# A change to a kernel

A Trainium2 kernel in raw Bass. Each change is traced through the code before it is run; then its result is given, and at the end why.

## The inputs

From the reference program:

~~~python
D_MODEL = 2048
BATCH = 1
SEQ = 256
DEPTH = 1
ATT_HEADS = 16
ATT_KV_HEADS = 2
HEAD_DIM = 64
ATT_WIDTH = ATT_HEADS * HEAD_DIM
KV_WIDTH = ATT_KV_HEADS * HEAD_DIM
GROUP = ATT_HEADS // ATT_KV_HEADS
WINDOW = 128
BLOCK = 128
ROT_DIM = HEAD_DIM // 4
ROPE_THETA = 500000.0
HG_HEADS = 8
HG_EXPAND = 128
HG_HEAD_V = 128
HG_F_WIDTH = HG_HEADS * HG_EXPAND
HG_V_WIDTH = HG_HEADS * HG_HEAD_V
CHUNK = 64
N_LB = DEPTH + 1
FFN_HIDDEN = ((8 * D_MODEL // 3 + 255) // 256) * 256
N_MOD = 6
IN_COLS = ATT_WIDTH + 2 * KV_WIDTH + 2 * HG_F_WIDTH + 2 * HG_V_WIDTH + 2 * D_MODEL
EPS = 1e-6
MIX_WIDTH = D_MODEL
HEAD_DIM_2 = 128
ATTN_WIDTH = MIX_WIDTH // 2
ATTN_HEADS = ATTN_WIDTH // HEAD_DIM_2
POOL_WIDTH = MIX_WIDTH - ATTN_WIDTH
POOL_WINDOWS = (2, 4, 8, 16)
POOL_GROUPS = len(POOL_WINDOWS)
POOL_GROUP_WIDTH = POOL_WIDTH // POOL_GROUPS
IN_WIDTH = 3 * ATTN_WIDTH + POOL_WIDTH
MOBA_BLOCK = 256
MOBA_TOPK = 3
Q_CHUNK = 64
REL_BUCKETS = 32
REL_MAX_DIST = 1024
NEG = -1e30
def setup_inputs(seed=0):
    out = dict(first_inputs(seed))
    for name, value in second_inputs(seed + 1).items():
        if name != "x":
            out[name + "_2"] = value
    return out
def setup_inputs(seed=0):
    import zlib
    import numpy as np
    out = dict(_drawn_inputs(seed))
    spreads = {}
    factors = {'attn_sinks': 2.972,
     'hg_lower_bounds': 3.87,
     'hg_norm': 3.149,
     'attn_norm_g_2': 5.415,
     'q_norm_g_2': 8.0,
     'k_norm_g_2': 8.0,
     'ffn_norm_g_2': 4.986,
     'conv_b_2': 8.0}
    for name, (base, spread) in spreads.items():
        noise = np.random.default_rng([zlib.crc32(name.encode()), seed]).standard_normal(out[name].shape)
        drawn = base * np.exp(spread * noise) if base else spread * noise
        out[name] = __import__('jax').numpy.asarray(drawn.astype(out[name].dtype))
    for name, factor in factors.items():
        out[name] = (out[name] * factor).astype(out[name].dtype)
    return out
~~~

## The kernel

This version passes the check below. Parts that the changes do not touch are left out, as marked.

~~~python
import math
import numpy as np
import concourse.bass as bass
from concourse import mybir
from contextlib import ExitStack
F32 = mybir.dt.float32
R32 = mybir.dt.float32r
BF16 = mybir.dt.bfloat16
I32 = mybir.dt.int32
ALU = mybir.AluOpType
ACT = mybir.ActivationFunctionType
AX = mybir.AxisListType
ds = bass.ds
P = 128
S = 256
D = 2048
DT = D // P
# ... lines 18 to 20 left out
HGH = 8
# ... lines 22 to 31 left out
KC = 4
CW = 256
# ... lines 34 to 39 stand in the diff
for _name, _w in (("c", DT), ("b_ada", 6 * DT), ("g_pre_mix", DT), ("g_post_mix", DT), ("g_pre_ffn", DT),
                  ("g_post_ffn", DT), ("sinks", HEADS1), ("lb0", HGH), ("lb1", HGH), ("hg_norm", 1),
                  ("attn_norm_g_2", DT), ("q_norm_g_2", 1), ("k_norm_g_2", 1), ("pool_scale_2", 8),
                  ("ffn_norm_g_2", DT), ("conv_w_2", 3 * 2 * HIDT), ("conv_b_2", 2 * HIDT)):
    PAR[_name] = (_n, _n + _w)
    _n += _w
NPAR = _n
CON = {}
# ... lines 48 to 103 left out
class Job:
    def __init__(self, name, iters, groups, ada=()):
        self.name, self.iters, self.groups, self.ada = name, iters, groups, list(ada)
        self.chunks = [g[2] // KC for g in groups]
        self.offs = [sum(self.chunks[:n]) for n in range(len(groups))]
# ... lines 109 to 120 stand in the diff
    with ctx:
        base = (nc.sbuf_base + 31) // 32 * 32
        ctx.enter_context(nc.sbuf_tensor("arena", [P, (nc.sbuf_usable_end - base - 64) // 4], F32))
        limit = nc.sbuf_usable_end
        cursor = [base]
        def place(name, shape, dt=F32, at=None):
            size = int(np.prod(shape[1:])) * (2 if dt == BF16 else 4)
            start = cursor[0] if at is None else at
            if at is None:
                cursor[0] = start + (size + 31) // 32 * 32
            assert start + size <= limit, (name, start + size - limit)
            return nc.alloc_sbuf_tensor_at(name, shape, dt, offset=start)
        par = place("par", [P, NPAR])
        con = place("con", [P, NCON])
        ones = place("ones", [P, P])
        ones_r = place("ones_r", [P, 2], R32)
# ... lines 137 to 143 stand in the diff
        rstd = place("rstd", [P, S])
        lnv = place("lnv", [P, S])
        raw = place("raw", [P, RING, KC, CW])
        w_hi = place("w_hi", [P, RING, KC, CW], R32)
        w_lo = place("w_lo", [P, RING, KC, CW], R32)
        half = place("half", [P, 2, 2, CW])
        X = place("X", [P, DT, 2 * S], R32)
        mx, mx1, negm, den, es = [place(n, [P, 2, 4]) for n in ("mx", "mx1", "negm", "den", "es")]
        lbc = place("lbc", [P, 6, HGH])
        REG = cursor[0]
        KB = 1024
# ... lines 155 to 160 left out
        proj = place("proj", [P, NP1, S], at=REG)
        QA, KA, VA, QH, FH, IH, GH = 0, 8, 9, 10, 18, 26, 34
        T0 = REG + NP1 * KB
        T1 = T0 + 31 * KB
# ... lines 165 to 174 left out
            ("cosk", [P, S], F32), ("sink_", [P, S], F32), ("cosq", [P, S], F32), ("sinq", [P, S], F32),
            ("kr", [P, S], F32), ("qr", [P, 2, S], F32))
# ... lines 177 to 184 stand in the diff
            ("hg_k", [P, S], F32), ("hg_v", [P, S], F32), ("v_rows", [P, 2, P], F32), ("s_ab", [P, 2, P], F32),
            ("s_c", [P, P], F32), ("p_c", [P, P], F32), ("r_c", [P, P], F32))
        u_a = place("u_a", [P, 2, CW], at=T0 + 29 * KB)
        hg_l = lnv
        masked = place("masked", [P, 8, P], at=T0)
        hsq = place("hsq", [P, 8, S], at=T0)
        hrs = place("hrs", [P, 8, S], at=T0 + 8 * KB)
# ... lines 192 to 201 stand in the diff
        sq = place("sq", [P, DT, S], at=REG + 48 * KB)
        sq_mix = place("sq_mix", [P, DT, S], at=REG)
        sq_ffn = place("sq_ffn", [P, DT, S], at=REG + 56 * KB)
        (t_g, sg, t_u, fullf) = seq(REG + 48 * KB, *[(n, [P, 2, CW], F32) for n in ("t_g", "sg", "t_u", "fullf")])
# ... lines 206 to 223 left out
        pss = ctx.enter_context(nc.psum_tensor("pss", [P, 4, 512], F32))
        def sem(name):
            return ctx.enter_context(nc.semaphore(name))
        landed = [sem(f"landed{n}") for n in range(RING)]
        raw_used = sem("raw_used")
        hi_ready = sem("hi_ready")
        pe_chunk = sem("pe_chunk")
        half_ready = sem("half_ready")
        ps_free = sem("ps_free")
# ... lines 233 to 239 stand in the diff
        dve_chain = sem("dve_chain")
        act_chain = sem("act_chain")
        act_parted, sp_parted, pool_parted = sem("act_parted"), sem("sp_parted"), sem("pool_parted")
        gate_ready, full_ready, fhi_ready, opnd_ready = sem("gate_ready"), sem("full_ready"), sem("fhi_ready"), sem("opnd_ready")
        sq_ready, ss_ready, rs_ready, nrm_full, nrm_hi, nrm_out = [sem(n) for n in
            ("sq_ready", "ss_ready", "rs_ready", "nrm_full", "nrm_hi", "nrm_out")]
        y_ready = sem("y_ready")
        out_done = sem("out_done")
        S1 = {n: sem("a1_" + n) for n in ("trig", "tab", "swap", "kr", "dup", "dupo", "vt", "vo", "qswap", "qr",
                                          "s", "mx", "e", "es", "pn", "pt", "pto", "pv", "hi", "lo", "kv_now", "step")}
        SH = {n: sem("hg_" + n) for n in ("act", "prep", "ln", "cp", "d", "exp", "pr", "vt", "vo", "sa", "sb", "ma", "mb",
                                          "sc", "sco", "o", "oo", "sq", "ss", "rs", "full", "hi", "lo", "lbm", "lbe")}
        S2 = {n: sem("a2_" + n) for n in ("sq", "ss", "rs", "qk", "vt", "vo", "row", "rowo", "dr", "hk", "s", "mx", "e",
                                          "pn", "pt", "pto", "pv", "ao", "hi", "lo", "mix", "mixp", "step", "pw", "pwm", "pfu", "phi", "plo")}
        gate_half, level_ld = sem("gate_half"), sem("level_ld")
        local, hl, mul_done, add_done, cmid = [sem(n) for n in ("dve_local", "hg_local", "mul_done", "add_done", "cmid")]
        SC = {n: sem("cv_" + n) for n in ("zero", "aff", "acc")}
        def col(i, c0, step):
            return c0 + i * step
        def wide(W, k0, kt, c0, step=0):
# ... lines 260 to 274 stand in the diff
            Job("up1b", 10, [wide(w_ffn_in, 0, DT, 12 * CW, CW), wide(w_ffn_in, 0, DT, HID + 12 * CW, CW)]),
            Job("dn1b", 2, [wide(w_ffn_out, 24, 20, n * CW, 4 * CW) for n in range(4)]),
            Job("in2", 4, [wide(w_in2, 0, DT, 0, 2 * CW), wide(w_in2, 0, DT, CW, 2 * CW)]),
            Job("in2v", 2, [wide(w_in2, 0, DT, 8 * CW, 2 * CW), wide(w_in2, 0, DT, 9 * CW, 2 * CW)]),
# ... lines 279 to 285 left out
        ADA_FIRST = 4
        r, h, G, m = RING, 0, 0, ADA_FIRST
        for n, j in enumerate(jobs):
# ... lines 289 to 305 stand in the diff
                return j, i, q
            if not final:
                return j, i + 1, q - j.n
            return (j.next, 0, q - j.n) if j.next is not None else None
        def half_slot(j, q):
# ... lines 311 to 322 stand in the diff
            return 2 * ((j.G0 + g) % 2)
# ... lines 324 to 329 left out
        def w_src(j, i, q):
            g, c = j.where[q]
            W, k0, kt, c0, step = j.groups[g]
            return W[:, k0 + c * KC:k0 + (c + 1) * KC, ds(c0 + i * step, CW)]
        def is_static(v):
            return isinstance(v, int)
        def is_first(v):
            return is_static(v) and v == 0
        def turns(eng, n, body):
            body(0)
            if n == 2:
                body(1)
            elif n > 2:
                with eng.Fori(1, n) as i:
                    body(i)
        def all_turns(eng, j, body, peel=False):
            if peel and j.iters > 2:
                body(j, 0, False)
                with eng.Fori(1, j.iters - 1) as i:
                    body(j, i, False)
            elif j.iters == 2:
                body(j, 0, False)
            elif j.iters > 2:
                with eng.Fori(0, j.iters - 1) as i:
                    body(j, i, False)
            body(j, j.iters - 1, True)
# ... lines 356 to 362 left out
        def runs(name):
            return name in RUN
# ... lines 365 to 368 left out
        def pooled(eng, step, g, pads):
# ... lines 370 to 374 left out
            src, dst, width = a, b, 1
            for _ in range(g + 1):
                step(eng.tensor_tensor(dst[:, :, 2 * width - 1:], src[:, :, 2 * width - 1:],
                                       src[:, :, width - 1:PW - width], ALU.add))
                src, dst, width = dst, (c if dst is b else b), 2 * width
# ... lines 380 to 383 left out
        def P_(name, a=0, b=None):
            lo, hi = PAR[name]
            return par[:, lo + a:(hi if b is None else lo + b)]
        def C_(name, a=0, b=None):
            lo, hi = CON[name]
            return con[:, lo + a:(hi if b is None else lo + b)]
        @block.sync
        def _(sp):
            sp.dma_start(par[:, :], params).then_inc(par_in, 16)
            ada_v = w_ada.rearrange("(k p) n -> p k n", p=P)
            def first_weights(q):
                sp.dma_start(raw[:, q, :, :], w_src(jobs[0], 0, q)).then_inc(landed[q], 16)
            for n in range(ADA_FIRST * DT):
                m, k, s = FIRST_BLOCKS[n // DT], n % DT, n % STAGES
                if n >= STAGES:
                    sp.wait_ge(stage_used, n - STAGES + 1)
                sp.dma_start(stage[s][:, :], ada_v[:, k, m * ADA_CB:(m + 1) * ADA_CB]).then_inc(staged[s], 16)
                if n == 5:
                    sp.dma_start(x1[:, :, :], xT.rearrange("(t p) s -> p t s", p=P)).then_inc(x_in, 16)
                if n == 9:
                    sp.dma_start(con[:, :], cons).then_inc(con_in, 16)
                if live and n in (2 * DT + 2, 2 * DT + 6):
# ... lines 406 to 428 stand in the diff
            return bass.AP(tensor=h, offset=0, ap=[[1, P], [HANKEL_W, HEADS2], [1, S]])
# ... lines 430 to 463 stand in the diff
                pool.dma_start(hank_dram.ap(), bias_row[0:HEADS2, :]).then_inc(S2["dr"], 16)
# ... lines 465 to 468 left out
                pool.wait_ge(level_ld, 32)
# ... lines 470 to 485 left out
        def _(act):
# ... lines 487 to 491 left out
            def apart():
                act.sem_inc(act_parted, 1)
            def split_first(*qs):
                for q in qs:
                    act.wait_ge(landed[q], 16)
                    nc.scalar.activation(w_hi[:, q, :, :], raw[:, q, :, :], ACT.Copy).then_inc(hi_ready, 1)
            def take_half(j, i, g):
# ... lines 499 to 502 left out
                nc.scalar.activation(half[:, b // 2, :, :], psg[:, b:b + 2, CW:2 * CW], ACT.Copy).then_inc(half_ready, 1)
            def job(j, after=None, side=None, funcs=None):
                if funcs:
                    act.preload_act_table(funcs)
                def turn(j, i, final):
# ... lines 508 to 517 stand in the diff
                        if p in j.ends:
                            g = j.ends[p]
                            take_half(j, i, g)
                            if after:
                                after(i, g)
                all_turns(act, j, turn)
# ... lines 524 to 535 left out
            def early_squares(sqb, stored):
                def after(i, g):
# ... lines 538 to 592 left out
            if runs("hg"):
# ... lines 594 to 622 left out
                def after(i, g):
# ... lines 624 to 630 left out
            if runs("m1"):
# ... lines 632 to 660 left out
                def after(i, g):
# ... lines 662 to 675 left out
            if runs("m2"):
                def after(i, g):
# ... lines 678 to 686 left out
            def swiglu_after(j, tb, sb, fb, k0):
                def after(i, g):
# ... lines 689 to 696 left out
            def conv_after(j, k0):
                def after(i, g):
# ... lines 699 to 730 left out
            if runs("in2"):
# ... lines 732 to 777 left out
                nc.scalar.activation(X[:, 8:16, 0:S], pful[:, :, :], ACT.Copy).then_inc(S2["phi"], 1)
# ... lines 779 to 789 left out
        def _(dve):
# ... lines 791 to 800 left out
            def split_first(*qs):
                for q in qs:
                    dve.wait_ge(hi_ready, q + 1)
                    nc.vector.tensor_tensor(w_lo[:, q, :, :], raw[:, q, :, :], w_hi[:, q, :, :].bitcast(F32),
                                            ALU.subtract).then_inc(raw_used, 1)
            def take_sum(j, i, g, dst):
# ... lines 807 to 845 stand in the diff
                            g = j.ends[p]
                            take_sum(j, i, g, dest(i, g))
                            if after:
# ... lines 849 to 855 stand in the diff
            def norm_operand(src, fullb, A, B):
# ... lines 857 to 877 left out
            nc.vector.memset(eps_col[:, 1:2], TINY).then_inc(SH["mb"], 1)
            nc.vector.memset(ones[:, :], 1.0).then_inc(ones_set, 1)
            dve.wait_ge(ones_set, 1)
            nc.vector.tensor_copy(ones_r[:, :], ones[:, 0:2]).then_inc(ones_set, 1)
            dve.wait_ge(par_in, 16)
            def first_block(n, between={}):
                for k in range(DT):
# ... lines 885 to 891 left out
                    ck, acc = P_("c", k, k + 1), first_acc[:, n % 2, :]
# ... lines 893 to 902 left out
                nc.vector.tensor_tensor(mod[:, m * 8:m * 8 + 8], pss[:, 3, 496:512:2], P_("b_ada", m * 8, m * 8 + 8), ALU.add
                                        ).then_inc(ada_out, 1)
# ... lines 905 to 985 left out
            if runs("hg"):
                SN = 7
                sn = [0]
                def side(b, p, final):
# ... lines 990 to 996 left out
                    if p == 1:
# ... lines 998 to 1002 left out
                        nc.vector.tensor_tensor(qr[:, :, :], q_cos[:, :, :], q_sin[:, :, :], ALU.add).then_inc(S1["qr"], 1)
                    if p == 5:
# ... lines 1005 to 1009 left out
                        nc.vector.tensor_tensor(es[:, :, :], negm[:, :, :], mid(sk, 2), ALU.add).then_inc(S1["mx"], 1)
# ... lines 1011 to 1017 left out
                    if p == 15:
                        dve.wait_ge(S1["hi"], b + 1)
                        nc.vector.tensor_tensor(attn_x[:, ds(2 * b, 2), S:2 * S], pss[:, 0, :].rearrange("p (a s) -> p a s", a=2),
                                                attn_x[:, ds(2 * b, 2), 0:S].bitcast(F32), ALU.subtract).then_inc(S1["lo"], 1)
                        assert sn[0] == SN, sn
                def after(i, g):
                    if g == 1:
                        dve.wait_ge(SH["act"], 3 * i + 2)
                        for a in range(2):
                            t = proj[:, ds(2 * i + FH + a, 1), :]
# ... lines 1028 to 1034 stand in the diff
                cum = decay[:, 6, :]
                PER = 4
                k = [0]
                def side(i, p, final):
# ... lines 1039 to 1045 left out
                    if q == 0:
# ... lines 1047 to 1058 left out
                        nc.vector.tensor_tensor(decay[:, 7, :].rearrange("p (n m) -> p n m", m=CH),
                                                cc[:, :, CH - 1:CH].broadcast_to((P, S // CH, CH)), cc,
                                                ALU.subtract).then_inc(SH["d"], 1)
# ... lines 1062 to 1084 left out
                def after(i, g):
# ... lines 1086 to 1100 left out
                nc.vector.tensor_tensor(hgrn_x[:, :, S:2 * S], hfull[:, :, :], hgrn_x[:, :, 0:S].bitcast(F32), ALU.subtract
                                        ).then_inc(SH["lo"], 1)
            if runs("m2"):
                dve.wait_ge(mul_done, 8)
                def after(i, g):
# ... lines 1106 to 1109 left out
                    dve.wait_ge(ps_free, sums_done(J["m2"], i, g))
                    nc.vector.tensor_tensor(u_h[:, :, :], u_h[:, :, :], t_h[:, :, :], ALU.mult).then_inc(mul_done, 1)
                    dve.wait_ge(mul_done, n + 9)
                    nc.vector.tensor_tensor(full[:, :, :], u_h[:, :, :], proj[:, ds(2 * n, 2), :], ALU.add).then_inc(full_ready, 1)
                    dve.wait_ge(fhi_ready, n + 1)
                    nc.vector.tensor_tensor(merged[:, ds(2 * n, 2), S:2 * S], full[:, :, :],
                                            merged[:, ds(2 * n, 2), 0:S].bitcast(F32), ALU.subtract).then_inc(opnd_ready, 1)
                job(J["m2"], lambda i, g: (u_h if g % 2 else t_h)[:, :, :], after)
            def residual(dst, coefs, k, first):
                rsn[0] += 1
                dve.wait_ge(rs_ready, rsn[0])
                for q in range(4):
                    t = slice(4 * q, 4 * q + 4)
                    here(nc.vector.tensor_tensor(y[:, t, :], y[:, t, :], mid(rstd[:, :], 4), ALU.mult))
                    for a in range(4):
                        n = 4 * q + a
                        ins = nc.vector.scalar_tensor_tensor(x_res[:, n, :], y[:, n, :], coefs[:, n:n + 1], x_res[:, n, :],
                                                             ALU.mult, ALU.add)
                    ins.then_inc(y_ready, 1)
                dve.wait_ge(y_ready, 4 * k)
# ... lines 1130 to 1137 stand in the diff
                residual(x_res, coef[:, 2, :], 1, True)
                rsn[0] += 1
                norm_operand(x_res, sq, coef[:, 1, :], M(3))
            def swiglu(j, k0, g0):
                def after(i, g):
                    if g == 1:
# ... lines 1144 to 1147 left out
                        nc.vector.tensor_tensor(hid[:, ds(2 * i, 2), S:2 * S], fullf[:, :, :],
                                                hid[:, ds(2 * i, 2), 0:S].bitcast(F32), ALU.subtract).then_inc(opnd_ready, 1)
                return after
            def add_y(j, dst):
                def after(i, g):
                    dve.wait_ge(ps_free, sums_done(j, i, g))
                    d = dst[:, ds(2 * (len(j.groups) * i + g), 2), :]
                    nc.vector.tensor_tensor(d, d, t_g[:, :, :], ALU.add).then_inc(add_done, 1)
                    dve.wait_ge(add_done, addn[j.name] + i * len(j.groups) + g + 1)
                return after
# ... lines 1158 to 1164 stand in the diff
                job(J["dn1b"], lambda i, g: t_g[:, :, :], add_y(J["dn1b"], y))
                residual(x_res, coef[:, 3, :], 2, False)
# ... lines 1167 to 1215 left out
            def conv(j, k0, f0, g0):
                def after(i, g):
# ... lines 1218 to 1230 left out
                    ins.then_inc(SC["acc"], 1)
                    if g == 1:
                        dve.wait_ge(gate_ready, g0 + i + 1)
                        dve.wait_ge(SC["acc"], 2 * (k0 + i) + 2)
                        nc.vector.tensor_tensor(cful[:, :, :], cacc[:, 1, :, :], csg[:, :, :], ALU.mult).then_inc(full_ready, 1)
                        dve.wait_ge(fhi_ready, f0 + i + 1)
                        nc.vector.tensor_tensor(hid[:, ds(2 * i, 2), S:2 * S], cful[:, :, :],
                                                hid[:, ds(2 * i, 2), 0:S].bitcast(F32), ALU.subtract).then_inc(opnd_ready, 1)
                return after
            if runs("up2a"):
# ... lines 1241 to 1246 left out
                for q in range(4):
                    t = slice(4 * q, 4 * q + 4)
                    nc.vector.tensor_tensor(x_res[:, t, :], x_res[:, t, :], y[:, t, :], ALU.add).then_inc(y_ready, 1)
        @block.tensor
# ... lines 1251 to 1263 stand in the diff
                        b, kt, x, s = bank_of(j, g), j.groups[g][2], xs(g), half_slot(j, p)
                        if c == 0 and group_no(j, 0, g) > 0:
                            pe.wait_ge(ps_free, sums_done(j, i, g) - 2)
                        if ready and is_first(i):
                            ready(g, c)
                        pe.wait_ge(raw_used, landing_of(j, i, p) + 1)
                        for k in range(KC):
                            kk = c * KC + k
                            for t in range(2):
                                hi = w_hi[:, s, k, t * P:(t + 1) * P]
                                lo = w_lo[:, s, k, t * P:(t + 1) * P]
                                o = psg[:, b + t, :]
                                if kk < kt - 1:
                                    mm(o, hi, x[:, kk, :], kk == 0, False)
                                    ins = mm(o[:, 0:S], lo, x[:, kk, 0:S], False, False)
                                else:
                                    mm(o[:, 0:S], lo, x[:, kk, 0:S], False, False)
                                    ins = mm(o, hi, x[:, kk, :], False, True)
                        ins.then_inc(pe_chunk, 1)
# ... lines 1283 to 1296 stand in the diff
                    if i == 1 and p == j.n // 2:
                        norm_sum(sqb, (0, 1))
                    if i == 1 and p == j.n - 2:
                        norm_sum(sqb, (2,))
                return side
# ... lines 1302 to 1312 left out
            def x_ready():
                k = nop[0]
                nop[0] += 1
                def ready(g, c):
# ... lines 1317 to 1320 left out
            def first_ada(n):
                pe.wait_ge(stage_used, (n + 1) * DT)
                if n:
                    pe.wait_ge(ada_out, n)
# ... lines 1325 to 1353 left out
            if runs("hg"):
                pe.wait_ge(S1["dupo"], 1)
                pe.wait_ge(S1["vo"], 1)
                def side(b, p):
# ... lines 1358 to 1360 left out
                    if p == 4:
                        pe.wait_ge(ada_out, b + J["hg"].m0)
                        pe.wait_ge(S1["lo"], b + 1)
# ... lines 1364 to 1379 left out
                    if p == 13:
                        pe.wait_ge(S1["pto"], b + 1)
                        for hh in range(4):
                            r0 = HD1 * (hh % 2)
                            o = pss[r0:r0 + HD1, 0, (hh // 2) * S:(hh // 2 + 1) * S]
                            v0, v1 = (v_now[:, a, :] for a in range(2))
                            mm(o[:, 0:P], v0, probs_t[:, hh, 0:P])
# ... lines 1387 to 1393 stand in the diff
                def side(i, p):
                    h, q = 2 * i + p // 6, p % 6
                    if q == 1:
                        pe.wait_ge(SH["cp"], 2 * h + 2)
                        pe.wait_ge(SH["oo"], h + 1)
                        for a in range(2):
# ... lines 1400 to 1405 stand in the diff
                            c = slice(a * P, (a + 1) * P)
# ... lines 1407 to 1410 left out
                    if q == 5:
                        pe.wait_ge(SH["ma"], h + 1)
                        mm(pss[:, 0, 0:P], r_c[:, :], p_c[:, :]).then_inc(SH["sc"], 1)
                        pe.wait_ge(SH["sco"], h + 1)
                        pe.wait_ge(SH["mb"], h + 2)
                        mm(pss[:, 2, 0:P], v_rows[:, 0, :], s_ab[:, 0, :])
                        mm(pss[:, 2, P:S], v_rows[:, 0, :], s_c[:, :], True, False)
# ... lines 1418 to 1423 stand in the diff
                ins.then_inc(SH["ss"], 1)
            if runs("m2"):
                def ready(g, c):
                    if (g, c) == (1, 0):
                        pe.wait_ge(SH["lo"], 1)
                job(J["m2"], lambda g: hgrn_x if g % 2 else X, ready)
            def operand_ready(k0):
                def ready(g, c):
                    if g == 0:
                        pe.wait_ge(opnd_ready, k0 + 2 * c + 2)
# ... lines 1434 to 1447 stand in the diff
                pe.wait_ge(rs_ready, nrm[0])
                norm_sum(sq)
            if runs("in2"):
                job(J["in2"], lambda g: X, x_ready())
                def side(i, p):
                    if p == 0 and i == 0:
                        pe.wait_ge(misc_in, 48)
                        mm(pss[0:HEADS2, 0, 0:S], relb[0:BUCKETS, :], hot[0:BUCKETS, :]).then_inc(S2["row"], 1)
# ... lines 1456 to 1521 left out
            if runs("out2"):
                def ready(g, c):
# ... lines 1524 to 1534 left out
def kernel(**inputs):
# ... lines 1536 to 1551 left out
    con, hot, level_mask, inv_count = constants()
# ... lines 1553 to 1561 left out
    ins = {}
# ... lines 1563 to 1570 left out
~~~

## The check

Each version is built for the chip and then run in the instruction-level simulator with its race detector on. The run must end, and the outputs must be finite and agree with the reference within bounds. A version can fail by a data race, a semaphore race, a deadlock, NaN or inf, wrong values, a read of memory that it has not written, or a refusal by the build. The simulator fills memory that was never written with NaN and refuses most reads of bytes that still belong to an earlier tile.

## Change 1, to the kernel above

~~~diff
--- before.py
+++ after.py
@@ -34,6 +34,8 @@
 RING = 4
 ADA_CB = 1024
 STAGES = 12
+GATE_CB = 512
+GATE_RING = 4
 FIRST_BLOCKS = (2, 0, 3, 1)
 PAR = {}
 _n = 0
@@ -109,12 +111,7 @@
         self.n = sum(self.chunks)
         self.where = [(g, c) for g in range(len(groups)) for c in range(self.chunks[g])]
         self.ends = {self.offs[g] + self.chunks[g] - 1: g for g in range(len(groups))}
-        self.per = self.n + len(self.ada)
-        self.at = [p + sum(a < p for a in self.ada) for p in range(self.n)]
-        assert iters == 1 or (self.per % RING == 0 and self.n % RING == 0 and len(groups) % 2 == 0)
-    def ada_at(self, k):
-        p = self.ada[k]
-        return self.at[p] + 1 + (k - self.ada.index(p))
+        assert iters == 1 or (self.n % RING == 0 and len(groups) % 2 == 0)
 def two_block_kernel(nc, xT, params, cons, level_in, count_in, hot_in, rel_bias, pos, w_ada, w_in, w_attn, w_hgrn, w_out,
                      w_ffn_in, w_ffn_out, w_in2, pool_w, w_out2, w_up, w_down, out, stop_after=None):
     ctx = ExitStack()
@@ -137,7 +134,8 @@
         ident_bf = place("ident_bf", [P, P], BF16)
         band_bf = place("band_bf", [P, 3 * P], BF16)
         level_mask = place("level_mask", [P, 8 * P])
-        inv_count = place("inv_count", [P, 4 * S], at=cursor[0] - 8 * P * 4)
+        LEVEL_AT = cursor[0] - 8 * P * 4
+        inv_count = place("inv_count", [P, 4 * S], at=LEVEL_AT)
         mod = place("mod", [P, 6 * DT])
         coef = place("coef", [P, 4, DT])
         eps_col = place("eps_col", [P, 2])
@@ -177,8 +175,6 @@
         (q_cos, q_sin) = seq(T0, ("q_cos", [P, 2, S], F32), ("q_sin", [P, 2, S], F32))
         (probs, probs_t) = seq(T0 + 14 * KB, ("probs", [P, 4, 3 * P], F32), ("probs_t", [P, 4, 3 * P], F32))
         (kd_now, v_now) = seq(T0 + 26 * KB, ("kd_now", [P, S], F32), ("v_now", [P, 2, HD1], F32))
-        ada_acc2 = place("ada_acc2", [P, 2, ADA_CB], at=T1 + 16 * KB)
-        ada_hl2 = place("ada_hl2", [P, 2, ADA_CB], R32, at=T1 + 16 * KB)
         (kd4, v4) = seq(T1 + 24 * KB, ("kd4", [P, 4, S], F32), ("v4", [P, 4, 2, HD1], F32))
         (decay, Pq, Rk, hg_q, hg_k, hg_v, v_rows, s_ab, s_c, p_c, r_c) = seq(
             T0, ("decay", [P, 8, S], F32), ("Pq", [P, 7, S], F32), ("Rk", [P, 7, S], F32), ("hg_q", [P, S], F32),
@@ -192,10 +188,14 @@
         hfull = place("hfull", [P, 8, S], at=T0 + 16 * KB)
         merged = place("merged", [P, DT, 2 * S], R32, at=T0)
         (t_h, u_h, full) = seq(REG + 16 * KB, *[(n, [P, 2, CW], F32) for n in ("t_h", "u_h", "full")])
-        ada_acc3 = place("ada_acc3", [P, 2, ADA_CB], at=REG + 24 * KB)
-        ada_hl3 = place("ada_hl3", [P, 2, ADA_CB], R32, at=REG + 24 * KB)
-        ada_acc4 = place("ada_acc4", [P, 2, ADA_CB], at=REG + 62 * KB)
-        ada_hl4 = place("ada_hl4", [P, 2, ADA_CB], R32, at=REG + 62 * KB)
+        def gate_ring(name, acc, *slots):
+            return (place(f"gate_acc_{name}", [P, GATE_CB], at=acc),
+                    [place(f"gate_w_{name}{n}", [P, GATE_CB], at=at) for n, at in enumerate(slots)])
+        in_mix = gate_ring("mix", T1 + 16 * KB, *[T1 + n * KB for n in (18, 20, 22, 30)])
+        in_m2 = gate_ring("m2", REG + 22 * KB, REG + 24 * KB, T1 + 32 * KB, LEVEL_AT, LEVEL_AT + 2 * KB)
+        in_out = gate_ring("out", REG + 24 * KB, *[REG + n * KB for n in (26, 28, 30, 32)])
+        in_dn = gate_ring("dn", REG + 64 * KB, *[REG + n * KB for n in (66, 68, 70, 72)])
+        GATES = {"hg": in_mix, "m1": in_mix, "m2": in_m2, "out": in_out, "dn1a": in_dn}
         x_res = place("x_res", [P, DT, S], at=REG + 90 * KB)
         y = place("y", [P, DT, S], at=REG + 74 * KB)
         hid = place("hid", [P, 24, 2 * S], R32, at=REG)
@@ -233,7 +233,8 @@
         par_in, con_in, x_in, misc_in = sem("par_in"), sem("con_in"), sem("x_in"), sem("misc_in")
         ones_set = sem("ones_set")
         x_back = sem("x_back")
-        ada_pair, ada_half, ada_split = sem("ada_pair"), sem("ada_half"), sem("ada_split")
+        gate_in = [sem(f"gate_in{n}") for n in range(GATE_RING)]
+        gate_used = sem("gate_used")
         ada_mm, ada_out = sem("ada_mm"), sem("ada_out")
         staged = [sem(f"staged{n}") for n in range(STAGES)]
         stage_used, mod_ready = sem("stage_used"), sem("mod_ready")
@@ -260,15 +261,15 @@
             return (W.rearrange("(k p) n -> p k n", p=P), k0, kt, c0, step)
         GATE_A, GATE_H = NP1 * P, NP1 * P + D
         def spread(n):
-            return [3 + k * (n - 3) // DT for k in range(DT)]
+            return [4 + k * (n - 5) // DT for k in range(DT)]
         jobs = [
             Job("kv", 1, [wide(w_in, 0, DT, KA * P)]),
             Job("qa", 2, [wide(w_in, 0, DT, 0, 2 * CW), wide(w_in, 0, DT, CW, 2 * CW)]),
             Job("hg", 4, [wide(w_in, 0, DT, t * P, CW) for t in (QH, FH, IH, GH)], spread(16)),
             Job("m1", 4, [wide(w_in, 0, DT, GATE_A, 2 * CW), wide(w_attn, 0, 8, 0, 2 * CW),
-                          wide(w_in, 0, DT, GATE_A + CW, 2 * CW), wide(w_attn, 0, 8, CW, 2 * CW)]),
+                          wide(w_in, 0, DT, GATE_A + CW, 2 * CW), wide(w_attn, 0, 8, CW, 2 * CW)], spread(12)),
             Job("m2", 4, [wide(w_in, 0, DT, GATE_H, 2 * CW), wide(w_hgrn, 0, 8, 0, 2 * CW),
-                          wide(w_in, 0, DT, GATE_H + CW, 2 * CW), wide(w_hgrn, 0, 8, CW, 2 * CW)]),
+                          wide(w_in, 0, DT, GATE_H + CW, 2 * CW), wide(w_hgrn, 0, 8, CW, 2 * CW)], spread(12)),
             Job("out", 2, [wide(w_out, 0, DT, n * CW, 4 * CW) for n in range(4)], spread(16)),
             Job("up1a", 12, [wide(w_ffn_in, 0, DT, 0, CW), wide(w_ffn_in, 0, DT, HID, CW)]),
             Job("dn1a", 2, [wide(w_ffn_out, 0, 24, n * CW, 4 * CW) for n in range(4)], spread(24)),
@@ -289,17 +290,19 @@
             j.r0, j.h0, j.G0, j.m0 = r, h, G, m
             j.next = jobs[n + 1] if n + 1 < len(jobs) else None
             j.prev = jobs[n - 1] if n else None
-            r += j.iters * j.per
+            r += j.iters * j.n
             h += j.iters * j.n
             G += j.iters * len(j.groups)
+            j.a0 = (m - ADA_FIRST) * DT
             m += j.iters if j.ada else 0
         J = {j.name: j for j in jobs}
+        GATE_FIRST = ADA_FIRST * (ADA_CB - GATE_CB)
         def landing(j, i, k):
-            return j.r0 + i * j.per + k
+            return j.r0 + i * j.n + k
         def slot_of(j, k):
             return (j.r0 + k) % RING
         def landed_at(j, i, k):
-            return 16 * ((j.r0 + k) // RING + 1) + i * (16 * j.per // RING)
+            return 16 * ((j.r0 + k) // RING + 1) + i * (16 * j.n // RING)
         def ahead(j, i, p, final):
             q = p + RING
             if q < j.n:
@@ -311,12 +314,12 @@
             return (j.h0 + q) % RING
         def landing_of(j, i, q):
             if q >= RING:
-                return landing(j, i, j.at[q - RING])
+                return landing(j, i, q - RING)
             if not is_first(i):
-                return landing(j, i - 1, j.at[j.n - RING + q])
+                return landing(j, i - 1, j.n - RING + q)
             if j.prev is None:
                 return q
-            return landing(j.prev, j.prev.iters - 1, j.prev.at[j.prev.n - RING + q])
+            return landing(j.prev, j.prev.iters - 1, j.prev.n - RING + q)
         def group_no(j, i, g):
             return j.G0 + i * len(j.groups) + g
         def bank_of(j, g):
@@ -406,23 +409,34 @@
                     first_weights(0 if n == 2 * DT + 2 else 1)
             for q in (2, 3) if live else ():
                 first_weights(q)
-            def load(j, i, k, src, flat_=False):
+            def load(j, i, k, src):
                 s = slot_of(j, k)
                 sp.wait_ge(raw_used, landing(j, i, k) - RING + 1)
                 if not is_static(i):
                     sp.sem_inc(sp_parted, 1)
-                dst = raw[:, s, :, :].rearrange("p k n -> p (k n)") if flat_ else raw[:, s, :, :]
-                sp.dma_start(dst, src).then_inc(landed[s], 16)
+                sp.dma_start(raw[:, s, :, :], src).then_inc(landed[s], 16)
+            def load_gate(j, i, k):
+                s = k % GATE_RING
+                if not (is_first(i) and j.a0 + k < GATE_RING):
+                    sp.wait_ge(gate_used, j.a0 + i * DT + k - GATE_RING + 1)
+                if not is_static(i):
+                    sp.sem_inc(sp_parted, 1)
+                sp.dma_start(GATES[j.name][1][s][:, :], ada_v[:, k, ds((j.m0 + i) * GATE_CB + GATE_FIRST, GATE_CB)]
+                             ).then_inc(gate_in[s], 16)
             def job_turn(j, i, final):
+                if is_first(i) and j.name == "m2":
+                    sp.wait_ge(SH["mb"], HGH + 1)
+                if is_first(i) and j.name == "out":
+                    sp.wait_ge(SH["lo"], 1)
                 for p in range(j.n):
                     nxt = ahead(j, i, p, final)
                     if nxt:
-                        load(j, i, j.at[p], w_src(*nxt))
-                    for k, a in enumerate(j.ada):
-                        if a == p:
-                            load(j, i, j.ada_at(k), ada_v[:, k, ds((j.m0 + i) * ADA_CB, ADA_CB)], True)
+                        load(j, i, p, w_src(*nxt))
+                    for k in range(len(j.ada)):
+                        if p == (j.ada[k - GATE_RING] if k >= GATE_RING else 0):
+                            load_gate(j, i, k)
             for j in live:
-                all_turns(sp, j, job_turn)
+                all_turns(sp, j, job_turn, bool(j.ada))
         def bcast_rows(a):
             return bass.AP(tensor=a.tensor, offset=a.offset, ap=[[0, P], [1, S]])
         def shifted_rows(h):
@@ -430,34 +444,15 @@
         @block.gpsimd
         def _(pool):
             pool.dma_start(pos_i[:, :], bcast_rows(pos)).then_inc(misc_in, 16)
-            def ada_pairs(acc, hl_, m, used):
-                pool.wait_ge(raw_used, used)
-                nc.gpsimd.tensor_tensor(acc[:, 0, :], acc[:, 0, :], acc[:, 1, :], ALU.add).then_inc(ada_pair, 1)
-                pool.wait_ge(ada_pair, m + 1 - ADA_FIRST)
-                pool.sem_inc(pool_parted, 1)
-                nc.gpsimd.tensor_copy(hl_[:, 1, :], acc[:, 0, :]).then_inc(ada_half, 1)
-                pool.wait_ge(ada_half, m + 1 - ADA_FIRST)
-                nc.gpsimd.tensor_tensor(hl_[:, 0, :], acc[:, 0, :], hl_[:, 1, :].bitcast(F32), ALU.subtract
-                                        ).then_inc(ada_split, 1)
-            def ada_job(j, acc, hl_):
-                def turn(i):
-                    ada_pairs(acc, hl_, j.m0 + i, landing(j, i, j.ada_at(15)) + 1)
-                turns(pool, j.iters, turn)
             pool.wait_ge(mod_ready, 2)
             pool.dma_start(level_mask[:, :], level_in).then_inc(level_ld, 16)
-            if runs("hg"):
-                ada_job(J["hg"], ada_acc2, ada_hl2)
             if runs("out"):
                 pool.wait_ge(pe_chunk, chunks_done(J["m2"], J["m2"].iters - 1, 3))
                 pool.dma_start(x_res[:, :, :], xT.rearrange("(t p) s -> p t s", p=P)).then_inc(x_back, 16)
-                pool.wait_ge(SH["mb"], HGH + 1)
-                pool.dma_start(inv_count[:, :], count_in).then_inc(level_ld, 16)
-                ada_job(J["out"], ada_acc3, ada_hl3)
-            if runs("dn1a"):
-                ada_job(J["dn1a"], ada_acc4, ada_hl4)
             if runs("in2"):
                 pool.wait_ge(pe_chunk, chunks_done(J["dn1b"], 1, 3))
                 pool.wait_ge(nrm_out, 12)
+                pool.dma_start(inv_count[:, :], count_in).then_inc(level_ld, 16)
                 pool.dma_start(hot[0:BUCKETS, :], hot_in).then_inc(misc_in, 16)
                 pool.dma_start(relb[0:BUCKETS, :], rel_bias).then_inc(misc_in, 16)
                 pool.wait_ge(S2["rowo"], 2)
@@ -508,10 +503,9 @@
                     for p in range(j.n):
                         nxt = ahead(j, i, p, final)
                         if nxt:
-                            k = j.at[p]
-                            act.wait_ge(landed[slot_of(j, k)], landed_at(j, i, k))
+                            act.wait_ge(landed[slot_of(j, p)], landed_at(j, i, p))
                             act.wait_ge(pe_chunk, j.h0 + i * j.n + p + 1)
-                            nc.scalar.activation(w_hi[:, half_slot(j, p), :, :], raw[:, slot_of(j, k), :, :], ACT.Copy
+                            nc.scalar.activation(w_hi[:, half_slot(j, p), :, :], raw[:, slot_of(j, p), :, :], ACT.Copy
                                                  ).then_inc(hi_ready, 1)
                         if side:
                             side(i, p, final)
@@ -807,39 +801,38 @@
                 b = bank_of(j, g)
                 dve.wait_ge(half_ready, group_no(j, i, g) + 1)
                 nc.vector.tensor_tensor(dst, psg[:, b:b + 2, 0:CW], half[:, b // 2, :, :], ALU.add).then_inc(ps_free, 1)
-            def ada_step(acc, s, landed_n, used_n, k):
-                w = raw[:, s, :, :].rearrange("p k n -> p (k n)")
+            def gate_step(j, i, k):
+                acc, slots = GATES[j.name]
+                s = k % GATE_RING
                 ck = P_("c", k, k + 1)
-                if k >= 2:
-                    dve.wait_ge(raw_used, used_n)
-                dve.wait_ge(landed[s], landed_n)
-                if k < 2:
-                    nc.vector.tensor_scalar(acc[:, k % 2, :], w, ck, None, ALU.mult).then_inc(raw_used, 1)
+                if k >= 1:
+                    dve.wait_ge(gate_used, j.a0 + i * DT + k)
+                elif not (is_first(i) and j.m0 == ADA_FIRST):
+                    dve.wait_ge(ada_mm, j.m0 + i)
+                dve.wait_ge(gate_in[s], 16 * ((j.a0 + k) // GATE_RING + 1) + i * (16 * DT // GATE_RING))
+                if k == 0:
+                    ins = nc.vector.tensor_scalar(acc[:, :], slots[s][:, :], ck, None, ALU.mult)
                 else:
-                    nc.vector.scalar_tensor_tensor(acc[:, k % 2, :], w, ck, acc[:, k % 2, :], ALU.mult, ALU.add
-                                                   ).then_inc(raw_used, 1)
-            def ada_result(m):
+                    ins = nc.vector.scalar_tensor_tensor(acc[:, :], slots[s][:, :], ck, acc[:, :], ALU.mult, ALU.add)
+                ins.then_inc(gate_used, 1)
+            def gate_result(m):
                 dve.wait_ge(ada_mm, m + 1)
-                nc.vector.tensor_tensor(mod[:, ds(m * 8, 8)], pss[:, 3, 496:512:2],
-                                        par[:, ds(m * 8 + PAR["b_ada"][0], 8)], ALU.add).then_inc(ada_out, 1)
-            def job(j, dest, after=None, side=None, acc=None):
+                nc.vector.tensor_tensor(mod[:, ds(m * 4 + 4 * ADA_FIRST, 4)], pss[:, 3, 504:512:2],
+                                        par[:, ds(m * 4 + 4 * ADA_FIRST + PAR["b_ada"][0], 4)], ALU.add).then_inc(ada_out, 1)
+            def job(j, dest, after=None, side=None):
                 def turn(j, i, final):
                     for p in range(j.n):
                         nxt = ahead(j, i, p, final)
                         if nxt:
                             dve.wait_ge(hi_ready, j.h0 + i * j.n + p + RING + 1)
                             hs = half_slot(j, p)
-                            nc.vector.tensor_tensor(w_lo[:, hs, :, :], raw[:, slot_of(j, j.at[p]), :, :],
+                            nc.vector.tensor_tensor(w_lo[:, hs, :, :], raw[:, slot_of(j, p), :, :],
                                                     w_hi[:, hs, :, :].bitcast(F32), ALU.subtract).then_inc(raw_used, 1)
                         if j.ada and p == 3 and not is_first(i):
-                            ada_result(j.m0 + i - 1)
+                            gate_result(j.m0 + i - 1)
                         for k, a in enumerate(j.ada):
                             if a == p:
-                                n = j.ada_at(k)
-                                if k == 0:
-                                    dve.wait_ge(ada_mm, j.m0 + i)
-                                back = landing(j, i, j.ada_at(k - 2)) + 1 if k >= 2 else None
-                                ada_step(acc, slot_of(j, n), landed_at(j, i, n), back, k)
+                                gate_step(j, i, k)
                         if side:
                             side(i, p, final)
                         if p in j.ends:
@@ -849,7 +842,7 @@
                                 after(i, g)
                 all_turns(dve, j, turn, bool(j.ada))
                 if j.ada:
-                    ada_result(j.m0 + j.iters - 1)
+                    gate_result(j.m0 + j.iters - 1)
             def bc(ap, shape):
                 return ap.broadcast_to(shape)
             nrm = [0]
@@ -1028,7 +1021,7 @@
                             ins = nc.vector.tensor_scalar(t, t, lbc[:, 5, ds(2 * i + a, 1)], lbc[:, 4, ds(2 * i + a, 1)],
                                                           ALU.mult, ALU.add)
                         ins.then_inc(SH["prep"], 1)
-                job(J["hg"], lambda i, g: proj[:, ds((QH, FH, IH, GH)[g] + 2 * i, 2), :], after, side, ada_acc2)
+                job(J["hg"], lambda i, g: proj[:, ds((QH, FH, IH, GH)[g] + 2 * i, 2), :], after, side)
             if runs("m1"):
                 dve.wait_ge(SH["act"], 12)
                 dve.wait_ge(level_ld, 16)
@@ -1130,8 +1123,8 @@
             def to_y(step, per):
                 return lambda i, g: y[:, ds(step * i + 2 * g, 2), :]
             if runs("out"):
-                job(J["out"], to_y(8, 4), acc=ada_acc3)
-                dve.wait_ge(ada_out, J["out"].m0 + 2)
+                job(J["out"], to_y(8, 4))
+                dve.wait_ge(ada_out, J["out"].m0)
                 here(nc.vector.scalar_tensor_tensor(coef[:, 1, :], M(4), 1.0, P_("g_pre_ffn"), ALU.add, ALU.mult))
                 here(nc.vector.tensor_tensor(coef[:, 2, :], M(2), P_("g_post_mix"), ALU.mult))
                 dve.wait_ge(x_back, 16)
@@ -1158,7 +1151,7 @@
             addn = {"dn1b": 0, "out2": 8, "dn2b": 16}
             if runs("up1a"):
                 job(J["up1a"], lambda i, g: (t_g, t_u)[g][:, :, :], swiglu(J["up1a"], 8, 16))
-                job(J["dn1a"], to_y(8, 4), acc=ada_acc4)
+                job(J["dn1a"], to_y(8, 4))
                 dve.wait_ge(ada_out, J["dn1a"].m0 + 2)
                 here(nc.vector.tensor_tensor(coef[:, 3, :], M(5), P_("g_post_ffn"), ALU.mult))
                 job(J["up1b"], lambda i, g: (t_g, t_u)[g][:, :, :], swiglu(J["up1b"], 20, 28))
@@ -1251,13 +1244,11 @@
         def _(pe):
             def mm(out_, l, r_, start=True, stop=True):
                 return nc.tensor.matmul(out_, l, r_, start=start, stop=stop)
-            def ada_sum(acc, m):
-                for t in range(8):
-                    for a in range(2):
-                        ins = mm(pss[:, 3, 496 + 2 * t:498 + 2 * t], acc[:, a, t * P:(t + 1) * P], ones_r[:, :],
-                                 a == 0, a == 1)
+            def gate_sum(acc):
+                for t in range(4):
+                    ins = mm(pss[:, 3, 504 + 2 * t:506 + 2 * t], acc[:, t * P:(t + 1) * P], ones[:, 0:2])
                 ins.then_inc(ada_mm, 1)
-            def job(j, xs, ready=None, side=None, acc=None):
+            def job(j, xs, ready=None, side=None):
                 def turn(i):
                     for p in range(j.n):
                         g, c = j.where[p]
@@ -1283,14 +1274,14 @@
                         if side:
                             side(i, p)
                         if j.ada and p == 2 and not is_first(i):
-                            ada_block(j.m0 + i - 1)
-                def ada_block(m):
-                    pe.wait_ge(ada_split, m + 1 - ADA_FIRST)
-                    pe.wait_ge(ada_out, m)
-                    ada_sum(acc, m)
+                            gate_block(i - 1)
+                def gate_block(i):
+                    pe.wait_ge(gate_used, j.a0 + (i + 1) * DT)
+                    pe.wait_ge(ada_out, j.m0 + i)
+                    gate_sum(GATES[j.name][0])
                 turns(pe, j.iters, turn)
                 if j.ada:
-                    ada_block(j.m0 + j.iters - 1)
+                    gate_block(j.iters - 1)
             nrm = [0]
             def early_sum(j, sqb):
                 def side(i, p):
@@ -1387,7 +1378,7 @@
                             mm(o[:, P:S], v0, probs_t[:, hh, P:2 * P], True, False)
                             ins = mm(o[:, P:S], v1, probs_t[:, hh, 2 * P:3 * P], False, True)
                         ins.then_inc(S1["pv"], 1)
-                job(J["hg"], lambda g: X, None, side, ada_hl2)
+                job(J["hg"], lambda g: X, None, side)
             if runs("m1"):
                 pe.wait_ge(S1["lo"], 5)
                 pe.wait_ge(ada_out, J["hg"].m0 + 4)
@@ -1400,6 +1391,8 @@
                             ins = nc.tensor.transpose(pss[:, 0, a * P:(a + 1) * P], hg_v[:, a * P:(a + 1) * P], C_("ident"))
                         ins.then_inc(SH["vt"], 1)
                     if q == 3:
+                        if p == 3:
+                            pe.wait_ge(ada_out, i + J["m1"].m0)
                         pe.wait_ge(SH["vo"], h + 1)
                         pe.wait_ge(SH["pr"], h + 1)
                         for a, s_ in enumerate(("sa", "sb")):
@@ -1418,6 +1411,7 @@
                         mm(pss[:, 2, P:S], v_rows[:, 1, :], s_ab[:, 1, :], False, True).then_inc(SH["o"], 1)
                 job(J["m1"], lambda g: attn_x if g % 2 else X, None, side)
                 pe.wait_ge(SH["oo"], HGH + 1)
+                pe.wait_ge(ada_out, J["m1"].m0 + 4)
                 pe.wait_ge(SH["sq"], 1)
                 for n in range(4):
                     ins = mm(pss[:, n, :], ones[:, :], hsq[:, 2 * n:2 * n + 2, :].rearrange("p a s -> p (a s)"))
@@ -1434,14 +1428,14 @@
                 return ready
             if runs("out"):
                 pe.wait_ge(SH["rs"], 1)
-                job(J["out"], lambda g: merged, operand_ready(0), early_sum(J["out"], sq_mix), ada_hl3)
+                job(J["out"], lambda g: merged, operand_ready(0), early_sum(J["out"], sq_mix))
                 pe.wait_ge(ada_out, J["out"].m0 + 2)
                 norm_sum(sq_mix, (3,))
                 pe.wait_ge(rs_ready, nrm[0])
                 norm_sum(sq)
             if runs("up1a"):
                 job(J["up1a"], lambda g: X, x_ready())
-                job(J["dn1a"], lambda g: hid, operand_ready(8), None, ada_hl4)
+                job(J["dn1a"], lambda g: hid, operand_ready(8))
                 job(J["up1b"], lambda g: X)
                 job(J["dn1b"], lambda g: hid, operand_ready(20), early_sum(J["dn1b"], sq_ffn))
                 norm_sum(sq_ffn, (3,))
~~~

### Trace

1. Hunks in order.
 - Constants: `GATE_CB = 512`, `GATE_RING = 4`.
 - Job: ada loads leave the raw ring, so `per` and `at` go.
 - Placement: `LEVEL_AT` gets a name. `ada_acc*` and `ada_hl*` give way to `gate_ring` sets in_mix, in_m2, in_out and in_dn.
 - Semaphores: `gate_in[4]` and `gate_used` replace `ada_pair`, `ada_half` and `ada_split`.
 - Jobs: `spread` changes; m1 and m2 now carry ada work; the `landing` arithmetic uses `j.n`.
 - SP: `load_gate` is new, with waits before m2 and out, and SP now peels.
 - Pool: the pair and split work goes; `inv_count` moves to in2.
 - ACT: raw slot indices.
 - DVE: `gate_step`, `gate_result`, and the out wait falls to `m0`.
 - PE: `gate_sum` into bank 3 columns 504..511, plus waits in m1.

2. Do the blocks cover the right columns? The first four 1024-wide blocks fill mod 0..31. Gates run m = 4..19 (hg 4, m1 4, m2 4, out 2, dn1a 2). m=4 reads weight columns 4*512+2048 = 4096 and writes mod 4*4+16 = 32. m=19 writes 92..95. At out, `ada_out >= 16` covers m up to 15, so M(2), M(3) and M(4) (columns 32..79) are complete. M(5) needs m 16..19, and `ada_out >= dn1a.m0 + 2 = 20` gives that.

3. Is `gate_sum` legal? `acc[:, t*P:(t+1)*P]` is F32 [128,128] and `ones[:, 0:2]` is F32. Each of the four matmuls starts and stops its own two columns, so one clearing bits does not spoil another. `504:512:2` picks 504, 506, 508 and 510, matching the four outputs.

4. Does the gate ring count properly? Load n waits `gate_used >= n-3`, so a slot is reused only after the step that read it, and that step waited for the slot's full 16. For m1 (a0 = 64), i=1, k=5: slot 1, wait 16*(69//4+1)+64 = 352, which is 22 transfers on slot 1. Loads before it there: n = 1, 5, ..., 85, also 22. One DMA is in flight per slot semaphore.

5. Can SP stall for ever? SP at p loads the raw chunk first, then waits for the DVE step k-4 at that same p. That step needs the split at p, whose load is already issued. m1 positions are 4,4,4,5,5,6,6,7,7,7,8,8,9,9,10,10. Steps 7, 8, 9 at p=7 were loaded at positions 5, 5, 6. No cycle appears.

6. PE at m1 `p == 3` waits `ada_out >= i + m0`. For i=1 this is 9: `gate_block(0)` runs at p=2, and DVE's result at its p=3 needs that sum and PE chunk 3, whose increment precedes PE's side call. The wait resolves.

7. Accumulator reuse: step k=0 waits `ada_mm >= m0+i`, so the previous sum has read it; steps k>=1 wait for the previous step's `gate_used`. The Trainium skill warns that a same-engine read after write needs a semaphore on VectorE, and this wait supplies it.

8. Now the bytes. GH = 34 plus 8 tiles makes NP1 = 42, which agrees with 1280 + 4096 columns over 128. So T0 = REG+42 KiB and T1 = REG+73 KiB. in_m2: acc REG+22..24, slot 0 REG+24..26, slot 1 T1+32 = REG+105..107, slots 2 and 3 the 4 KiB of level_mask. m2's t_h, u_h and full end at REG+22, and proj is read there only below REG+16. The level_mask slots wait for `SH["mb"] >= 9`, the last mask use.

9. What else lies at REG+105? `x_res = place("x_res", [P, DT, S], at=REG + 90 * KB)` is 16*256*4 = 16 KiB, REG+90..106. Slot 1 therefore shares REG+105..106 with `x_res[:, 15, :]`. Is the handover ordered?

10. The writer of x_res is Pool: `pool.wait_ge(pe_chunk, chunks_done(J["m2"], J["m2"].iters - 1, 3))`, then `pool.dma_start(x_res...)`. By its arguments the wait is for the last PE chunk of m2, chunk 11 of turn 3. Nothing about `gate_used` or `gate_in` is waited for on Pool.

11. Does PE's chunk 11 imply DVE has finished with slot 1? In turn 3 the slot-1 steps are k = 1, 5, 9, 13 at p = 4, 6, 7, 9. Chunk 11 waits `raw_used >= landing(j, 3, 7) + 1`, the DVE split at p=7. That split precedes steps 7, 8, 9 at p=7 and step 13 at p=9 in DVE order.

12. Other links into PE: group 3 opens at p=10 with `ps_free >= sums_done - 2`. Two alternating bank pairs make that the sum of group 1, taken at DVE p=5 (`sums_done` itself is left out). Group 2's sum at p=9 is not required. m2's `ready` applies only at the first turn, and `gate_block(3)` follows after all chunks, so it does not precede the `pe_chunk` increment.

13. So DVE's read of slot 1 in step 13, and SP's DMA filling it (issued at p = ada[9] = 7, after step 9), have no path to the Pool DMA. The two DMAs run on different queues, and the Trainium skill says only a completion semaphore orders DMAs. By timing step 13 may well finish first, since PE still has chunks 10 and 11 after the one DVE's p=9 split needs, but no semaphore enforces it. Two unordered accesses to REG+105..106 remain.

14. Remaining places. in_out begins at REG+24 after `SH["lo"]`; its slots lie over IH tiles, dead after m1. in_dn at REG+64..74 ends where y starts and lies above sq_ffn's later use. `inv_count` now arrives in in2, long after m2's gates. in_mix slot 3 at T1+30..32 starts where v4 ends; whatever earlier tile held it sits in left-out lines.

15. Weighing: column arithmetic, ring counts and bank 3 close. The one open fault is m2's slot 1 over the tail of x_res: Pool's reload waits for PE chunks only, while a gate load and a DVE gate read of the same bytes may still be pending. A race detector that follows semaphores should report a data race there; a failure of that kind is forecast.

Verdict before the run: it fails with a data race (chance of passing: 14 in 100).

### Result

The version failed with a data race.

~~~text
RaceCondition: Single-core race (core 0)
WRITE(x_res_149) without proper synchronization with prior op WRITE(gate_w_m21_136) that updates gate_in1 to 768, but this WRITE only waited on gate_in1 >= 752. Both are SDMA packets (numbered per (queue, engine) ring, over the whole run, in the order their producers registered them): prior is packets on HWDGE queue of SP (qSPDynamicHW) engines 0,1,2,3,4,5,6,7,8,9,10,11,12,13,14,15 (#436 on engine 0); current is packets on SWDGE queue 0 (qPoolDynamic) engines 0,1,2,3,4,5,6,7,8,9,10,11,12,13,14,15 (#2 on engine 0): different DMA queues, and nothing but a waited semaphore orders packets across q [cut]
Prior Instruction I-1532 :  SP DMACopy wait:S[gate_used]>=186 out=[dt.float32@gate_w_m21_136_set:[[512, 128], [1, 512]]] in=[dt.float32@in_w_ada_set+20456960:[[12288, 128], [1, 512]]] queue=qSPDynamicHW mode=Copy oob_is_err=True cce_op=AluOpType.bypass single_packet=False ant_dge_precooked=True  update:S[gate_in1]+=16
Current Instruction I-2811 :  PL DMACopy wait:S[pe_chunk]>=180 out=[dt.float32@x_res_149_set:[[4096, 128], [256, 16], [1, 256]]] in=[dt.float32@in_xT_set:[[256, 128], [32768, 16], [1, 256]]] queue=qPoolDynamic mode=Copy oob_is_err=True cce_op=AluOpType.bypass single_packet=False ant_dge_precooked=False  update:S[x_back]+=16
~~~

## Trying a fix

Steps 9 to 13 found it: `gate_w_m21` and `x_res` share REG+105..106. The prior wait `gate_used` 186 identifies k = 13 of m2's turn 3; Pool knows only `gate_in1` 752 through `pe_chunk` 180. Pool must wait for m2's last gate step; the message is cut.

~~~diff
--- before.py
+++ after.py
@@ -449,4 +449,5 @@
             if runs("out"):
                 pool.wait_ge(pe_chunk, chunks_done(J["m2"], J["m2"].iters - 1, 3))
+                pool.wait_ge(gate_used, J["m2"].a0 + J["m2"].iters * DT)
                 pool.dma_start(x_res[:, :, :], xT.rearrange("(t p) s -> p t s", p=P)).then_inc(x_back, 16)
             if runs("in2"):
~~~

The wait is for 128 + 4 * 16 = 192. DVE reaches 190 only after `gate_in1` is 768 and slot 1 is read, so both accesses precede the reload. DVE needs nothing from this Pool DMA in m2, so no cycle forms. Later increments follow the counted ones on DVE and are safe. The remaining risk is an overlap or a count in out, dn1a or in2 that left-out lines hold and the first fault hid. Chance of passing: 79 in 100.

The patched version passed the check.

The run confirms that the added wait removes the race; the patched version was not run on a chip. It cures the fault and keeps the gate ring's layout. The try's "Pool must wait for m2's last gate step" is too strong: slot 1 is last read at k = 13, which brings `gate_used` to 190, so 192 adds steps 14 and 15.

## Why change 1 failed

The rule that decides the case comes from the message and the Trainium skill: only a waited semaphore orders DMAs on different queues. The version before the change had the same Pool wait, but its m2 carried no gate loads and had no slot over `x_res`.

On a chip nothing orders the writes either: gate weights may land over `x_res` tile 15, or x over the weights (not run).

The trace in hindsight. Steps 9 to 13 decided it: the shared bytes, the Pool wait on PE chunks only, and the k=13 load issued after the p=7 split. The result confirms that pair and the value 186 implied by the ring.

Step 14 is false where it says that in_dn "lies above sq_ffn's later use". `sq_ffn` spans REG+56..72 KiB and overlaps in_dn's REG+64..72; only time separates them, since it serves dn1b, after dn1a.

Step 12 rested on the left-out `sums_done`, and step 14 left in_mix slot 3 to unseen lines; the patched version passes with both unchanged.

To carry over. When a streaming ring is placed over bytes that a later DMA refills, on the same queue or another, check that waited semaphores order the refill after the last load and the last read of the ring slot that it covers. Another engine's progress in the same job serves only if it implies both.
